# A change to a kernel

A Trainium2 kernel in raw Bass. Each change is traced through the code before it is run; then its result is given, and at the end why.

## The inputs

From the reference program:

~~~python
D_MODEL = 1024
BATCH = 1
SEQ = 256
DEPTH = 4
CTX_LEN = 256
GRID_W = 64
N_MIXERS = 3
WIDTH = D_MODEL
POOL_WINDOWS = (2, 4, 8, 16)
N_POOL_GROUPS = 4
POOL_GROUP = WIDTH // N_POOL_GROUPS
HEAD_DIM = 64
N_HEADS = WIDTH // HEAD_DIM
WIN_ROWS_MAX = 8
WIN_COLS = 16
CONV_WIDTH = 3
EPS = 1e-6
N_POOL_LAYERS = (DEPTH + 2) // 3
N_NA_LAYERS = (DEPTH + 1) // 3
N_CONV_LAYERS = DEPTH // 3
DEPTH_2 = 2
CHUNK = 64
D_HEAD = 64
QBLOCK = 128
ROPE_THETA = 10000.0
A_HEADS = 4
A_DV = 2 * D_HEAD
B_HEADS = 8
B_LOOKBACK = 8
B_BAND = (B_LOOKBACK + 1) * CHUNK
B_MAX_REL = 256
B_REL_SIZE = CHUNK + B_MAX_REL
C_HEADS = 4
C_DV = 2 * D_HEAD
N_BRANCH = 3
D_FF = 2816
A_QK = A_HEADS * 2 * D_HEAD
A_V = A_HEADS * A_DV
B_QKV = B_HEADS * D_HEAD
C_QK = C_HEADS * D_HEAD
C_V = C_HEADS * C_DV
SPLITS = (A_QK, A_QK, A_V, B_QKV, B_QKV, B_QKV, C_QK, C_QK, C_V, C_V, N_BRANCH * D_MODEL)
IN_COLS = sum(SPLITS)
_drawn_inputs = setup_inputs
def setup_inputs(seed=0):
    out = dict(first_inputs(seed))
    for name, value in second_inputs(seed + 1).items():
        if name != "x":
            out[name + "_2"] = value
    return out
def setup_inputs(seed=0):
    import zlib
    import numpy as np
    out = dict(_drawn_inputs(seed))
    spreads = {}
    factors = {'norm_g': 2.746,
     'na_rpb': 8.0,
     'conv_db': 8.0,
     'ffn1_norm_2': 3.905,
     'a_q_norm_2': 7.157,
     'a_k_norm_2': 6.998,
     'a_lambda_k1_2': 3.426,
     'a_subln_2': 13.165,
     'b_q_norm_2': 8.0,
     'b_k_norm_2': 8.0,
     'c_out_norm_2': 6.845,
     'ffn2_norm_2': 3.981,
     'b_rel_bias_2': 3.465}
    for name, (base, spread) in spreads.items():
        noise = np.random.default_rng([zlib.crc32(name.encode()), seed]).standard_normal(out[name].shape)
        drawn = base * np.exp(spread * noise) if base else spread * noise
        out[name] = __import__('jax').numpy.asarray(drawn.astype(out[name].dtype))
    for name, factor in factors.items():
        out[name] = (out[name] * factor).astype(out[name].dtype)
    return out
~~~

## The kernel

This version passes the check below. Parts that the changes do not touch are left out, as marked.

~~~python
from contextlib import ExitStack
import concourse.bass as bass
from concourse import mybir
F32 = mybir.dt.float32
F32R = mybir.dt.float32r
ALU = mybir.AluOpType
ACT = mybir.ActivationFunctionType
AX = mybir.AxisListType
P = 128
D = 1024
SEQ = 256
NT = SEQ // P
# ... lines 13 to 15 left out
HD = 64
# ... lines 17 to 21 left out
FF = 2816
FF_PAIRS, FF_REST = 5, 256
IN_COLS = 7680
# ... lines 25 to 45 left out
NA_COLS, NA_CTX, CTX_RES = 4096, 8192, 12288
# ... lines 47 to 49 left out
POOL_REACH = max(POOL_WINDOWS) // 2
ZT, ZT_ROW, CONV_Y = 8192, SEQ + 2, 8192 + 8 * (SEQ + 2)
NA_ROW = 7680
NA_ORDER = (0, 4, 5, 2, 3, 1, 6, 7)
# ... lines 54 to 59 stand in the diff
CV_ORDER = (2, 4, 3, 5, 0, 6, 1, 7)
CV_Z_BANK, CV_P_BANK = (4, 6, 4, 6), (6, 7, 6, 7)
CV_TAP_BANK = 5
MIX_ORDER = (1, 0, 4, 3, 2, 5, 6, 7, 8, 9, 10, 11, 12, 13, 14)
# ... lines 64 to 72 left out
PLAN = [("p0_in", 16, 4), ("p0_grp", 2, 0), ("p0_out", 8, 2), ("na_in", 32, 8), ("na_out", 8, 2),
# ... lines 74 to 87 left out
class Signal:
    def __init__(self, sem, name, marks):
        self.sem, self.name, self.n, self.marks = sem, name, 0, marks
    def one(self, what):
        self.n += 1
        self.marks[self.name, what] = self.n
        return 1
    def count(self, what):
        return self.marks.get((self.name, what), 1)
def on(base, step, i):
    return base if i is None else i * step + base
def free(ap, dims, at=0):
    return bass.AP(ap.tensor, ap.offset + at, [list(ap.ap[0])] + [list(d) for d in dims])
# ... lines 101 to 106 stand in the diff
            return ctx.enter_context(nc.sbuf_tensor(name, shape, dt))
        def sem(name):
            return ctx.enter_context(nc.semaphore(name))
# ... lines 110 to 115 left out
        proj = sb("proj", [P, NT * IN_COLS])
        bias = sb("bias", [P, 3072])
        pt = sb("pt", [P, 2048])
# ... lines 119 to 126 left out
        rope = sb("rope", [P, 2, NT, HD])
        head_gain = sb("head_gain", [P, 2, HD])
# ... lines 129 to 138 left out
        proj_r = nc.alloc_sbuf_tensor_at("proj_r", [P, NT * IN_COLS], F32R, offset=nc.lookup_mloc(proj).addr)
        ps = ctx.enter_context(nc.psum_tensor("ps", [P, 8, 512], F32))
        raw_in = [sem(f"raw_in{s}") for s in range(SLOTS)]
        ada_in = [[sem(f"ada_in{u}{k}") for k in range(4)] for u in range(2)]
        ada_used, ada_turned, ada_read = sem("ada_used"), sem("ada_turned"), sem("ada_read")
        ada_part, ada_totalled = sem("ada_part"), sem("ada_totalled")
        hi_done = sem("hi_done")
        lo_done = sem("lo_done")
        group_used = sem("group_used")
        acc_free = [sem("acc_free0"), sem("acc_free1")]
        param_in, x_in, ctx_in, const_in = sem("param_in"), sem("x_in"), sem("ctx_in"), sem("const_in")
        bias_in = [sem("bias_in0"), sem("bias_in1")]
        scratch_in, rel_in = sem("scratch_in"), sem("rel_in")
        gate_kept, gate_in = sem("gate_kept"), [sem("gate_in0"), sem("gate_in1")]
        bias_masked = sem("bias_masked")
# ... lines 154 to 159 stand in the diff
        def reads(b, i=None):
            return on(b // 2 + 2, 1, i)
        def ada_place(a):
# ... lines 163 to 165 left out
        def ada_slot(k, a):
            if ada_place(a):
                return proj[:, 8192 + k * 1024:8192 + (k + 1) * 1024]
            return (pt[:, 0:1024], pt[:, 1024:2048], bias[:, 2048:3072], free(proj[:, 0:1], [[1, 1024]], 14336))[k]
        def ada_sum(a, c, dims, at=0):
            return free(full[:, 0:1], dims, (c if conditions(a) > 1 else a % 2) * 512 + at)
# ... lines 172 to 178 left out
        def qk_lo(chunk, rows, at, n):
            o, _ = qk_lo_at(chunk)
            return proj_r[rows, o + at:o + at + n]
# ... lines 182 to 188 left out
        def keys_low(hp):
            return free(proj_r[:, 0:1], [[2 * SEQ, 2], [1, SEQ]], qk_lo_at(key_chunk(hp))[0])
        def keys_bank(hp):
# ... lines 192 to 198 stand in the diff
        def mix_rows_of(i, dims, c=0, at=0):
            return free(full[:, 0:1], dims, (i % 2) * 768 + c * 384 + at)
        def turn_bank(key, t, u):
# ... lines 202 to 221 left out
        def pool_rows(where, streams, c0, n, t0, width, step=1):
            base, at = {"h": (proj[:, 0:1], 0), "two": (qt[:, 0:1, 0:1], 16 * SEQ), "four": (full[:, 0:1], 1024)}[where]
# ... lines 224 to 229 left out
        def pool_gate(f, streams, n=512):
            return free(proj[:, 0:1], [[1, n]], POOL_GATE + f * SEQ * streams)
# ... lines 232 to 249 left out
        def head_rope(m, half=None):
            at, n = ((0, HD) if half is None else (NT * HD + half * 32, 32))
            return free(qt[:, 0:1, 0:1], [[HD, NT], [0, 8], [1, n]], 20 * SEQ + m * 256 + at)
        def plain_rope(half=None):
            at, n = ((0, HD) if half is None else (NT * HD + half * 32, 32))
# ... lines 255 to 266 left out
        def _(sp):
            sent = [0]
            def send(src, dst_shape, i=None):
                g = sent[0]
                slot, prev = g % SLOTS, g - SLOTS
                if prev >= 0:
                    sp.wait_ge(group_used, on(prev + 1, 8, i))
                dst = free(raw[:, slot, 0:1], dst_shape)
                sp.dma_start(dst, src).then_inc(raw_in[slot], 16)
                sent[0] += 1
            def ada_weights(a, some=range(4)):
                v = I["ada_w"][ADA_ORDER[a] // ADA_COLS].rearrange("(c p) n -> p c n", p=P)
                for k in some:
                    before = a - 2 if a <= ADA_PAIRED else a - 1
                    if before >= 0:
                        sp.wait_ge(ada_used, 4 * before + k + 1)
# ... lines 283 to 291 left out
            def narrow(w, blocks, nw, stage=None, prev=None, order=None):
# ... lines 293 to 298 left out
                if stage:
                    for g in range(4 * blocks):
# ... lines 301 to 307 left out
                        if g == 7 and prev:
                            for nb in range(2):
                                x_made(sp, prev, 1, nb)
                            if prev == "p0_out":
                                sp.wait_ge(scratch_in, 16)
# ... lines 313 to 337 left out
            def send_table(dst, src):
                sp.dma_start(dst, src).then_inc(table_in, 16)
            def tables_of(l, part):
                if part == 0:
                    for k, name in enumerate(("a_q_norm_2", "a_k_norm_2")):
                        send_table(head_gain[:, k, :], bass.AP(I[name].tensor, l * HD, [[0, P], [1, HD]]))
                    for k, name in enumerate(("b_q_norm_2", "b_k_norm_2")):
                        for p in (0, HD):
                            send_table(mix_cols[p:p + HD, k:k + 1], bass.AP(I[name].tensor, l * HD, [[1, HD], [1, 1]]))
                if part == 1:
                    for h in range(4):
                        send_table(mix_cols[:, 2 + h:3 + h], bass.AP(I["c_out_norm_2"].tensor, l * 512 + h * P, [[1, P], [1, 1]]))
                    send_table(mix_cols[:, 6:7], bass.AP(I["a_subln_2"].tensor, l * 128, [[1, P], [1, 1]]))
                    if l == 0:
                        sp.wait_ge(rel_in, 16 * 2 * LAYERS)
                    send_table(free(bias[:, 0:1], [[P, 8], [1, P]], 0), bass.AP(rel_rows.tensor, l * P * REL_PITCH + 256,
                                                                            [[REL_PITCH - 1, P], [REL_HEAD, 8], [1, P]]))
                if part == 2:
                    for k, name in enumerate(("a_lambda_q1_2", "a_lambda_k1_2", "a_lambda_q2_2", "a_lambda_k2_2")):
                        send_table(free(qt[:, 0:1, 0:1], [[1, HD]], 22 * SEQ + k * HD), bass.AP(I[name].tensor, l * HD, [[0, P], [1, HD]]))
                    send_table(free(bias[:, 0:1], [[SEQ, 8], [1, SEQ]], 1024), bass.AP(rel_rows.tensor, l * P * REL_PITCH + 128,
                                                                              [[REL_PITCH - 1, P], [REL_HEAD, 8], [1, SEQ]]))
            def keep_rel(l):
                for o, n in ((0, REL_ROW), (REL_ROW, REL_PITCH - REL_ROW)):
                    sp.dma_start(rel_rows[l, :, o:o + n], bass.AP(I["rel"].tensor, l * REL_ROW, [[0, P], [1, n]])).then_inc(rel_in, 16)
            def keep_gates(l):
                sp.wait_ge(dve_done, dve_s.count(("gate_cols", l)))
                for j in range(4):
                    sp.dma_start(bass.AP(gate_scratch.tensor, 2 * D * l + 32 * j, [[P, 2 * KC], [1, 32]]),
                                 gate_cols[32 * j + 16:32 * j + 32, :]).then_inc(gate_kept, 16)
            def gate_rows(l, slots, free_at):
                sp.wait_ge(gate_kept, gates_kept(l))
                sp.wait_ge(ada_used, free_at)
                for s, (where, o) in enumerate(slots):
                    sp.dma_start(free(where[:, 0:1], [[P, KC], [1, P]], o),
                                 bass.AP(gate_scratch.tensor, 2 * D * l + P * s, [[0, P], [2 * P, KC], [1, P]])).then_inc(gate_in[s], 16)
            def pool_weights(j, stage, prev=None):
# ... lines 375 to 380 left out
                gate_rows(3 * j, ((pt, 0), (pt, D))[:2 - j], 4 * max(ADA_AT[stage].values()) + 2)
            ada_weights(0)
            ada_weights(1, (0, 1))
            sp.wait_ge(param_in, 16 * PARAMS)
# ... lines 385 to 387 left out
            for j in range(8):
                if j < 6:
                    sp.wait_ge(dve_done, dve_s.count(("na_l", 2 * j + 1)))
                    load_bias(j + 2)
                send(I["na_w_out"][0][j * P:(j + 1) * P, :], [[1, D]])
                if j in (1, 3):
                    keep_rel(j // 2)
            gate_rows(1, ((bias, 2048),), 4 * max(ADA_AT["na_in"].values()) + 3)
            keep_gates(2)
            narrow(I["conv_w_in"][0], 8, 512, "cv_in", "na_out", CV_ORDER)
            wide(I["conv_w_out"][0], 8)
            gate_rows(2, ((pt, 0),), 4 * max(ADA_AT["cv_in"].values()) + 1)
            pool_weights(1, "p3_in", "cv_out")
# ... lines 401 to 423 left out
            for t, nb in ((0, 0), (0, 1), (1, 0)):
                half = slice(nb * 512, (nb + 1) * 512)
                x_made(sp, last_sum, t, nb)
                sp.dma_start(tile_rows[:, t, half], x_res[:, t, half]).then_inc(out_done, 16)
            quarter = slice(512, 768)
            sp.wait_ge(dve_done, dve_s.count(("last_quarter", 0)))
            sp.dma_start(tile_rows[:, 1, quarter], x_res[:, 1, quarter]).then_inc(out_done, 16)
            sp.wait_ge(out_done, 80)
        @block.gpsimd
        def _(pool):
# ... lines 434 to 438 left out
            def masked(hp):
                pool.wait_ge(bias_in[hp % 2], 128 * (hp // 2 + 1))
                both = free(bias[:, 0:1], [[SEQ, 4], [1, SEQ]], (hp % 2) * 1024)
# ... lines 442 to 459 left out
        def _(act):
            parts = [0]
            def split(n, i=None):
                for _ in range(n):
# ... lines 464 to 468 left out
                    act.activation(w_hi[:, g % SLOTS, :], raw[:, g % SLOTS, :],
                                   ACT.Copy).then_inc(hi_done, 1)
# ... lines 471 to 506 left out
            def rows_normed(key, t):
                act.wait_ge(dve_done, dve_s.count(("rinv", key, t)))
                act.activation(pj(t * D, D, D, t=0), stream(t), ACT.Copy, scale=rstat[:, t:t + 1]).then_inc(act_done, act_s.one(("xn", key, t)))
# ... lines 510 to 512 left out
            def gained(key, t, u, l):
                n = KC // units_of(t)
                act.wait_ge(pe_done, pe_s.count(("tp", key, t, u)))
                for f in range(u * n, (u + 1) * n):
                    v = ps[:, turn_bank(key, t, u), (f % n) * P:(f % n + 1) * P]
                    last = act.activation(v, v, ACT.Identity, scale=gains[:, l, t // 2, f:f + 1],
                                          bias=mods[:, 24 * l + f, t // 2:t // 2 + 1])
                last.then_inc(act_done, act_s.one(("full", key, t, u)))
            def high_of_tile(key, t, prev=None, half=None, some=None, by_act=()):
                n = KC // units_of(t)
                for u in some or (range(units_of(t)) if half is None else units_of_half(t, half)):
# ... lines 524 to 528 left out
                    act.activation(xt_hi[t // 2][:, u * n:(u + 1) * n, (t % 2) * P:(t % 2 + 1) * P],
                                   ps[:, turn_bank(key, t, u), 0:n * P].rearrange("p (c n) -> p c n", c=n),
                                   ACT.Copy).then_inc(act_done, act_s.one(("xhi", key, t, u)))
# ... lines 532 to 571 left out
            def pool_layer(name, j, streams):
                g, b = G0[name + "_in"], B0[name + "_in"]
                def pooled_high(k):
                    if k < 2:
                        act.wait_ge(dve_done, dve_s.count(("pooled", name, k)))
                        act.wait_ge(group_used, g + 12 + k + 1)
                        act.activation(pooled_out(k, streams), pooled_rows(k, streams),
                                       ACT.Copy).then_inc(act_done, act_s.one(("xhi", name + "d", 0, k)))
                        return
                    for s in range(streams):
                        act.wait_ge(pe_done, pe_s.count(("tp", name + "d", s, k)))
                        act.wait_ge(group_used, g + 12 + k + 1)
                        act.activation(xt_hi[s][:, 2 * k:2 * k + 2, :], ps[:, pooled_bank(streams, k, s), :].rearrange("p (c n) -> p c n", c=2),
                                       ACT.Copy).then_inc(act_done, act_s.one(("xhi", name + "d", s, k)))
# ... lines 586 to 640 left out
            def na_high(k):
                act.wait_ge(pe_done, pe_s.count(("tp", "naq", 0, k)))
                act.activation(qk_hi[:, 2 * k:2 * k + 2, :], ps[:, NA_TURN_BANK[k], :].rearrange("p (c n) -> p c n", c=2),
                               ACT.Copy, scale=0.125).then_inc(act_done, act_s.one(("qk_hi", "na", k)))
            def na_keys_high(n):
                act.wait_ge(group_used, G0["na_in"] + 4 * n + 4)
                for hp in range(4 * n - 12, 4 * n - 8):
                    act.activation(keys_high(hp), ps[:, keys_bank(hp), :].rearrange("p (s n) -> p s n", s=2),
                                   ACT.Copy).then_inc(act_done, act_s.one(("keys", hp)))
            def na_z_high(k):
                act.wait_ge(dve_done, dve_s.count(("na_z", k)))
                act.wait_ge(group_used, end_of("na_in") + 1)
                act.activation(xt_hi[0][:, 2 * k:2 * k + 2, :], ps[:, NA_Z_BANK[k], :].rearrange("p (c n) -> p c n", c=2),
                               ACT.Copy).then_inc(act_done, act_s.one(("xhi", "naz", 0, k)))
# ... lines 655 to 659 left out
            def na_layer():
# ... lines 661 to 663 left out
                na_keys_high(3)
                split(2)
                na_keys_high(4)
# ... lines 667 to 676 stand in the diff
                    if 1 <= i <= NA_UNITS:
                        u = i - 1
                        act.wait_ge(dve_done, dve_s.count(("na_m", u)))
                        for c in range(2):
                            e = na_rows_of(u, [[1, 512]], c * 512)
# ... lines 682 to 698 stand in the diff
                            split(1)
                    if 1 <= i <= len(NA_LATE):
                        na_high(NA_LATE[i - 1])
# ... lines 702 to 704 left out
                for t in range(NT):
                    for h in range(4):
                        v = pj(4 * D - SEQ + h * HD, HD, NA_COLS, t=t)
                        r = NA_INV + 24 + 4 * t + h
                        last = act.activation(v, v, ACT.Copy, scale=rstat[:, r:r + 1])
# ... lines 710 to 713 left out
            def conv_layer():
                g, b = G0["cv_in"], B0["cv_in"]
                def high_of_p(k):
                    act.wait_ge(dve_done, dve_s.count(("full", "cvp", 0, k)))
                    act.activation(xt_hi[1][:, 2 * k:2 * k + 2, :], ps[:, CV_P_BANK[k], :].rearrange("p (c n) -> p c n", c=2),
                                   ACT.Copy).then_inc(act_done, act_s.one(("xhi", "cvp", 0, k)))
# ... lines 720 to 733 left out
            def ffn(name, l):
# ... lines 735 to 737 left out
                def pair(n, i=None, ahead=0):
                    split(4 - ahead, i)
                    act.wait_ge(group_used, on(g + 8 * n + 3 + 1, 8, i))
                    rows = pj(0, FF, FF)[:, :, bass.ds(on(n * 512, 512, i), 512)]
                    if late:
                        for t in range(NT):
                            last = act.activation(rows[:, t], ps[:, 2 * (b % 2) + t, :], ACT.Silu, scale=rstat[:, t:t + 1])
                    else:
                        last = act.activation(rows, ps[:, 2 * (b % 2):2 * (b % 2) + 2, :], ACT.Silu)
# ... lines 747 to 749 left out
                def high_of_hidden(j):
# ... lines 751 to 755 left out
                    act.activation(xt_hi[hidden_buffer(j)][:, 2 * (j % 4):2 * (j % 4) + 2, :], ps[:, 4 + j % 4, :].rearrange(
                        "p (c n) -> p c n", c=2), ACT.Copy).then_inc(act_done, act_s.one(("xhi", key, 0, j)))
# ... lines 758 to 779 left out
            def mix(l):
# ... lines 781 to 790 left out
                def root(n):
                    act.wait_ge(dve_done, dve_s.count(("hss", l, n)))
                    c = MIX_STAT[n]
                    act.activation(rstat[:, c:c + 16], stat[:, c:c + 16], ACT.Sqrt, bias=eps[:],
                                   scale=1.0 / HD).then_inc(act_done, act_s.one(("hrms", l, n)))
                def turned(k):
                    act.wait_ge(pe_done, pe_s.count(("tp", f"q{l}", 0, k)))
                    chunk = MIX_TURNS[k][1]
                    act.activation(qt[:, chunk:chunk + 2, :], ps[:, 4 + k % 2, :].rearrange("p (c n) -> p c n", c=2),
                                   ACT.Copy, scale=0.125 if k >= 2 else 1.0).then_inc(act_done, act_s.one(("qt", l, k)))
# ... lines 801 to 811 left out
                def probabilities(i):
# ... lines 813 to 815 left out
                    act.activation(pt[:, (i % 2) * 768:(i % 2) * 768 + 384], ps[:, 6, 0:384],
                                   ACT.Copy).then_inc(act_done, act_s.one(("apt0", l, i)))
# ... lines 818 to 831 left out
                def b_high(i):
                    act.wait_ge(pe_done, pe_s.count(("ao", l, i)))
                    act.activation(qk_hi[:, MIX_Y[1][2] + i - 4, :], ps[:, 7, 0:SEQ],
                                   ACT.Copy).then_inc(act_done, act_s.one(("xhi", f"y1{l}", 0, i - 4)))
# ... lines 836 to 881 left out
                for k in range(4):
                    act.wait_ge(pe_done, pe_s.count(("tp", f"m{l}", 0, k)))
                    act.wait_ge(group_used, end_of(stage) + 1)
                    act.activation(xt_hi[0][:, 2 * k:2 * k + 2, :], ps[:, MERGED_BANK[k], :].rearrange("p (c n) -> p c n", c=2),
                                   ACT.Copy).then_inc(act_done, act_s.one(("xhi", f"m{l}", 0, k)))
# ... lines 887 to 965 left out
        def _(pe):
            held, turned = {}, set()
            def read_out(bank):
                if bank in held:
                    reader, what = held.pop(bank)
                    pe.wait_ge(reader.sem, reader.count(what))
# ... lines 972 to 1197 left out
            def pool_layer(name, l, streams):
# ... lines 1199 to 1226 left out
                for f in range(8):
# ... lines 1228 to 1234 left out
                    if streams > 1:
                        if f == 0:
                            pe.wait_ge(ada_read, max(ADA_AT["p0_in"].values()) + 1)
# ... lines 1238 to 1277 left out
            def na_scores(u):
# ... lines 1279 to 1281 left out
                for part, kc in ((0, key_chunk(hp)), (1, key_chunk(hp) + 4)):
                    for term in range(3):
                        for c in range(2):
                            rows = slice(c * HD, (c + 1) * HD)
                            q = qk_lo(hp, rows, at, P) if term == 1 else qk_hi[rows, hp, at:at + P]
                            keys = qk_lo(kc, rows, 0, SEQ) if term == 2 else qk_hi[rows, kc, :]
# ... lines 1288 to 1290 left out
            def na_turned(u):
                for c in range(2):
                    pe.wait_ge(act_done, act_s.count(("na_e", u, c)))
                    read_out(6 + c)
                    for k in range(4):
                        last = pe.transpose(ps[:, 6 + c, k * P:(k + 1) * P], na_rows_of(u, [[1, P]], c * 512 + k * P), ident[:])
# ... lines 1297 to 1304 stand in the diff
                    for c in range(2):
                        h = 2 * (u // 2) + c
                        if k < 2:
                            v = pj(2 * D + h * HD, HD, NA_COLS, t=k)
# ... lines 1309 to 1315 stand in the diff
                g, b = G0["na_in"], B0["na_in"]
                first_block("na_in", 512, "na", turns={(1, 1): 2, (1, 2): 3})
                for j in range(1, 3):
                    one_block(b + j, g + 4 * j, 512, (0, 1, 2, 3), ada=ada_of("na_in", j),
                              after=max(ada_of("na_in", j - 1).values(), default=None), ctx_key="na" if j == 1 else None)
# ... lines 1321 to 1330 left out
                for k in range(4):
# ... lines 1332 to 1334 left out
                    if k == 0:
                        pe.wait_ge(ada_read, max(ADA_AT["na_in"].values()) + 1)
                        na_turn(0)
                        na_turn(1)
                def out_group(k):
# ... lines 1340 to 1344 left out
                    go, bo = G0["na_out"], B0["na_out"]
# ... lines 1346 to 1353 left out
                def turn_gate(k):
                    reader = dve_s if k < 3 else act_s
                    pe.wait_ge(reader.sem, reader.count(("na_g", k)))
# ... lines 1357 to 1365 left out
                for i in range(NA_UNITS + 2):
                    if i < NA_UNITS:
# ... lines 1368 to 1371 left out
                        na_scores(i)
                        if i != 8:
                            gate_part(i)
# ... lines 1375 to 1384 stand in the diff
                        gate_part(i)
                    if 1 <= i <= len(NA_LATE):
                        if i == 1:
# ... lines 1388 to 1390 left out
                na_values(NA_UNITS - 1)
# ... lines 1392 to 1395 left out
                last_chunks("na_out", "naz", 4, 8, (0, 1), lambda k: k, "cv")
            def conv_layer():
                g, b = G0["cv_in"], B0["cv_in"]
                def block(n):
                    one_block(b + n, g + 4 * n, 512, (0, 1), ada=ada_of("cv_in", n),
                              after=max(ada_of("cv_in", n - 1).values(), default=None), between=between.get(n))
# ... lines 1402 to 1464 left out
            def mix(l):
# ... lines 1466 to 1477 left out
                def turn_heads(k):
                    if k in (6, 7):
                        pe.wait_ge(acc_free[(b + 3) % 2], reads(b + 3))
                    else:
                        pe.wait_ge(dve_done, dve_s.count(("rows", l, min(k // 2, 2))))
                    turn(f"q{l}", 0, k, lambda t, c: pj(MIX_TURNS[k][0] + c * P, P, IN_COLS, t=t),
                         ((act_s if k < 4 else dve_s), ("qt", l, k)), bank=4 + k % 2)
                def scores(i):
                    if i in (0, 4):
                        pe.wait_ge(dve_done, dve_s.count(("keys", l, BK if i else AK)))
                    for k in {0: (2, 3), 4: (6, 7), 8: (8, 9)}.get(i, ()):
                        reader = act_s if k < 4 else dve_s
                        pe.wait_ge(reader.sem, reader.count(("qt", l, k)))
# ... lines 1491 to 1498 left out
                    for o, still, moving in parts:
                        for c in range(2):
                            rows = slice(c * HD, (c + 1) * HD)
# ... lines 1502 to 1513 left out
                def values(i):
                    if i in (0, 4, 8):
                        n = {0: 4, 4: 5, 8: 7}[i]
                        pe.wait_ge(acc_free[(b + n) % 2], reads(b + n))
                    if i < MIX_SOFT:
                        pe.wait_ge(act_done, act_s.count(("apt0", l, i)))
                        if i >= 4:
                            pe.wait_ge(dve_done, dve_s.count(("apt1", l, i)))
                    else:
                        pe.wait_ge(dve_done, dve_s.count(("al", l, i)))
                    read_out(7)
                    if 4 <= i < MIX_SOFT:
                        for t in range(NT):
                            for kt in range(t + 1):
                                for c in range(2):
                                    e = (i % 2) * 768 + c * 384 + (t + kt) * P
                                    last = pe.matmul(ps[c * HD:(c + 1) * HD, 7, t * P:(t + 1) * P],
                                                     pj(BV + (2 * (i - 4) + c) * HD, HD, IN_COLS, t=kt), pt[:, e:e + P],
                                                     start=kt == 0, stop=kt == t)
                        last.then_inc(pe_done, pe_s.one(("ao", l, i)))
                        held[7] = (dve_s, ("xt", f"y1{l}", 0, i - 4))
                        return
                    for c in range(1 if i < 4 else 2):
                        col = AV + i * P if i < 4 else CV + (2 * (i - 8) + c) * P
                        for t in range(NT):
                            for kt in range(t + 1):
                                e = (i % 2) * 768 + c * 384 + (t + kt) * P
                                w = pt[:, e:e + P] if i < MIX_SOFT else full[:, e:e + P]
                                o = (c * 2 + t) * P
                                last = pe.matmul(ps[:, 7, o:o + P], w, pj(col, P, IN_COLS, t=kt), start=kt == 0, stop=kt == t)
                    last.then_inc(pe_done, pe_s.one(("ao", l, i)))
                    held[7] = (dve_s, ("aout", l, i))
# ... lines 1546 to 1610 left out
            pe.transpose(ps[:, 4, 112:240], proj[:, P:2 * P], ident[:]).then_inc(pe_done, pe_s.one("cols"))
# ... lines 1612 to 1622 left out
        def _(dve):
# ... lines 1624 to 1774 left out
            def gated_sum(stage, key, t, nb):
# ... lines 1776 to 1779 left out
                rows, o = (bias, 2048) if key == "na" else (pt, (t // 2) * D)
                dve.tensor_tensor(v, v, rows[:, o + nb * 512:o + (nb + 1) * 512], ALU.mult).then_inc(dve_done, dve_s.one(("gated", stage, t, nb)))
# ... lines 1782 to 1831 left out
            def pool_layer(name, l, j, streams):
                g, b = G0[name + "_in"], B0[name + "_in"]
                def pooling():
# ... lines 1835 to 1838 left out
                    def rows(c, t, width):
# ... lines 1840 to 1887 left out
                for n in range(3):
# ... lines 1889 to 1893 left out
                    for s in range(streams):
                        to = free(proj[:, 0:1], [[1, 1024]], (0 if n else POOL_TOKENS) + s * 1024)
# ... lines 1896 to 1919 left out
            def na_layer():
# ... lines 1921 to 1936 left out
                    last.then_inc(acc_free[(b + n) % 2], 1)
                def values(u):
                    dve.wait_ge(pe_done, pe_s.count(("na_out", u)))
# ... lines 1940 to 1949 stand in the diff
                    if u == NA_UNITS - 1:
                        dve.wait_ge(dve_done, dve_s.count(("na_r", u)))
                        r = rstat[:, NA_INV + 24:NA_INV + 32]
# ... lines 1953 to 1958 left out
                def gate_scaled(k):
# ... lines 1960 to 1962 left out
                    for t in range(NT):
                        o = 3 * D + k * SEQ + t * NA_COLS
                        gate = free(proj[:, 0:1], [[HD, 4], [1, HD]], o)
                        last = dve.scalar_tensor_tensor(out=gate, in0=gate, scalar=0.5,
                                                        in1=free(rstat[:, 0:1], [[1, 4], [0, HD]], NA_INV + 8 * k + 4 * t),
                                                        op0=ALU.mult, op1=ALU.mult)
# ... lines 1969 to 1975 stand in the diff
                    dve.wait_ge(act_done, act_s.count(("xhi", "naz", 0, k)))
                    dve.tensor_tensor(xt_lo[0][:, 2 * k:2 * k + 2, :], ps[:, NA_Z_BANK[k], :].rearrange("p (c n) -> p c n", c=2),
                                      xt_hi[0][:, 2 * k:2 * k + 2, :].bitcast(F32), ALU.subtract)\
                       .then_inc(dve_done, dve_s.one(("xt", "naz", 0, k)))
                for i in range(NA_UNITS + 2):
# ... lines 1981 to 1987 stand in the diff
                                          free(bias[:, 0:1], [[512, 2], [1, SEQ]], ((i // 2) % 2) * 1024 + (i % 2) * SEQ),
                                          ALU.add).then_inc(dve_done, dve_s.one(("na_l", i)))
                        dve.wait_ge(dve_done, dve_s.count(("na_l", i)))
                        dve.reduce_max(stat[:, (i % 4) * 2:(i % 4) * 2 + 2], na_rows_of(i, [[512, 2], [1, 512]]),
# ... lines 1992 to 1994 left out
                    if i == NA_UNITS:
                        gated(0)
                    if i >= 2:
# ... lines 1998 to 2005 stand in the diff
                        z_low(0)
                        gated(1)
                        z_low(1)
# ... lines 2009 to 2011 left out
                values(NA_UNITS - 1)
# ... lines 2013 to 2016 left out
            def conv_layer():
# ... lines 2018 to 2027 left out
                def z_turned(h, some):
                    dve.wait_ge(acc_free[(b + 2 * h + 1) % 2], reads(b + 2 * h + 1))
                    last = squares_turned(
                        lambda q, n: free(proj[32 * q:32 * q + 32, 0:1], [[ZT_ROW, 4], [P, NT], [1, 32]], ZT + 4 * h * ZT_ROW + 1 + n),
                        lambda i, n: free(proj[32 * i:32 * i + 32, 0:1], [[P, 4], [NA_COLS, NT], [1, 32]], D + h * 512 + n), some)
                    if 3 in some:
                        last.then_inc(dve_done, dve_s.one(("zt", h)))
                def taps(k):
# ... lines 2036 to 2038 left out
                    for tap in (1, 0, 2):
                        for f in (2 * k, 2 * k + 1):
                            acc = ps[:, CV_TAP_BANK, (f % 2) * SEQ:(f % 2 + 1) * SEQ]
                            z = free(proj[:, 0:1], [[1, SEQ]], ZT + f * ZT_ROW + tap)
# ... lines 2043 to 2045 left out
                            else:
                                y = free(proj[:, 0:1], [[1, SEQ]], CONV_Y + f * SEQ) if tap == 2 else acc
# ... lines 2048 to 2055 left out
                def times_conv(k):
                    dve.wait_ge(pe_done, pe_s.count(("tp", "cvp", 0, k)))
                    v = ps[:, CV_P_BANK[k], :]
                    dve.tensor_tensor(v, v, free(proj[:, 0:1], [[1, 512]], CONV_Y + k * 512), ALU.mult)                       .then_inc(dve_done, dve_s.one(("full", "cvp", 0, k)))
# ... lines 2060 to 2064 left out
                dve.memset(free(proj[:, 0:1], [[ZT_ROW, 8], [1, 1]], ZT + SEQ + 1), 0.0).then_inc(dve_done, dve_s.one("cv_pad"))
# ... lines 2066 to 2093 left out
            def ffn(name, l):
# ... lines 2095 to 2105 left out
                def turned(k):
# ... lines 2107 to 2111 left out
                    for i in range(4):
                        for q in range(4):
                            rows = free(proj[32 * i:32 * i + 32, 0:1], [[P, n], [FF, NT], [1, 32]], 4 * k * P + 32 * q)
# ... lines 2115 to 2117 left out
                for i in range(FF_PAIRS):
                    dve.wait_ge(group_used, g + 8 * i + 7 + 1)
                    dve.wait_ge(acc_free[b % 2], reads(b + 2 * i))
                    gated(pj(i * 512, 512, FF), 2 * ((b + 1) % 2), slice(0, 512)).then_inc(acc_free[(b + 1) % 2], 1)
                    if i < 2:
                        turned(i)
                for j in range(11):
                    if j == 2:
# ... lines 2126 to 2128 left out
                        gated(h, 2 * (b % 2), slice(FF_REST, 2 * FF_REST)).then_inc(acc_free[b % 2], 1)
# ... lines 2130 to 2138 left out
            def mix_tables(l, j):
# ... lines 2140 to 2144 left out
                if j == 2:
                    dve.wait_ge(dve_done, dve_s.count(("lam_p", l, 2)))
                    dve.tensor_reduce(lam[:, 0:2], free(qt[:, 0:1, 0:1], [[2 * HD, 2], [1, HD]], 22 * SEQ), AX.X, ALU.add).then_inc(dve_done, dve_s.one(("lam_in", l)))
# ... lines 2148 to 2162 left out
            def mix(l):
# ... lines 2164 to 2203 left out
                dve.tensor_tensor(k, k, head_rstd(0), ALU.mult).then_inc(dve_done, dve_s.one(("rows", l, 0)))
# ... lines 2205 to 2209 left out
                dve.wait_ge(dve_done, dve_s.count(("rows", l, 0)))
# ... lines 2211 to 2293 left out
                def probabilities(i):
# ... lines 2295 to 2297 left out
                    dve.tensor_copy(pt[:, (i % 2) * 768 + 384:(i % 2) * 768 + 768], ps[:, 7, 0:384]).then_inc(dve_done, dve_s.one(("apt1", l, i)))
# ... lines 2299 to 2522 left out
~~~

## The check

Each version is built for the chip and then run in the instruction-level simulator with its race detector on. The run must end, and the outputs must be finite and agree with the reference within bounds. A version can fail by a data race, a semaphore race, a deadlock, NaN or inf, wrong values, a read of memory that it has not written, or a refusal by the build. The simulator fills memory that was never written with NaN and refuses most reads of bytes that still belong to an earlier tile.

## Change 1, to the kernel above

~~~diff
--- before.py
+++ after.py
@@ -54,6 +54,7 @@
 NA_EARLY, NA_LATE = (0, 1), (2, 3)
 NA_TURN_BANK = (6, 7, 3, 3)
 NA_UNITS = 16
+NA_SQUARED = (0, 2, 4, 6, 8, 10)
 NA_Z_BANK = (3, 5, 6, 7)
 NA_INV = 16
 REL_PITCH = 3072
@@ -101,6 +102,7 @@
 def program(nc, I, out, marks):
     na_rows = nc.dram_tensor("na_rows", (GRID_W, NA_ROW), F32, kind="Internal").ap()
     rel_rows = nc.dram_tensor("rel_rows", (LAYERS, P, REL_PITCH), F32, kind="Internal").ap()
+    na_squares = nc.dram_tensor("na_squares", (P, 1024), F32, kind="Internal").ap()
     gate_scratch = nc.dram_tensor("gate_scratch", (DEPTH, KC, 2, P), F32, kind="Internal").ap()
     with ExitStack() as ctx:
         def sb(name, shape, dt=F32):
@@ -154,6 +156,7 @@
         table_in = sem("table_in")
         final_gain_in = sem("final_gain_in")
         decay_in = sem("decay_in")
+        na_kept, na_placed = sem("na_kept"), sem("na_placed")
         out_done = sem("out_done")
         pe_done, act_done, dve_done = sem("pe_done"), sem("act_done"), sem("dve_done")
         pe_s, act_s, dve_s, part_s = (Signal(x, n, marks) for x, n in ((pe_done, "pe"), (act_done, "act"), (dve_done, "dve"), (ada_part, "part")))
@@ -192,7 +195,13 @@
             b = B0["na_in"] + 3 + hp // 4
             return 2 * (b % 2) + hp % 2 + 4 * (hp % 4 // 2)
         def na_out_bank(u):
-            return 2 if u < NA_UNITS - 3 else 4
+            return 3 if u == NA_SQUARED[-1] else 2 if u < NA_UNITS - 3 else 4
+        def na_due(i):
+            return [u for u in range(NA_UNITS - 1) if u + (5 if u in NA_SQUARED else 3) == i]
+        def na_last_of(k):
+            return 4 * k + 2 if 4 * k + 2 in NA_SQUARED else 4 * k + 3
+        def na_placed_rows(dims, at=0, rows=slice(0, P)):
+            return free(proj[rows, 0:1], dims, CTX_RES + D + at)
         def na_rows_of(u, dims, at=0):
             where, o = ((full, 0), (full, 1024), (proj, CTX_RES))[u % 3]
             return free(where[:, 0:1], dims, o + at)
@@ -667,10 +676,24 @@
                 split(4)
                 na_high(0)
                 na_high(1)
+                def keep_squares(u):
+                    act.wait_ge(dve_done, dve_s.count(("na_sq", u)))
+                    if u:
+                        act.wait_ge(na_placed, 64 * (u // 2))
+                    act.dma_start(na_squares[:], bias[:, 2048:3072]).then_inc(na_kept, 16)
+                def place_squares(u):
+                    act.wait_ge(na_kept, 16 * (u // 2 + 1))
+                    if u:
+                        act.wait_ge(pe_done, pe_s.count(("na_out", u - 2)))
+                    for kq in range(4):
+                        act.dma_start(na_placed_rows([[256, 4], [1, 256]], 0, slice(32 * kq, 32 * kq + 32)),
+                                      bass.AP(na_squares.tensor, 256 * kq, [[1024, 32], [32 * 1024, 4], [1, 256]])).then_inc(na_placed, 16)
                 for i in range(NA_UNITS + 2):
                     if i < NA_UNITS:
                         act.wait_ge(pe_done, pe_s.count(("na_s", i)))
-                        if i >= 3:
+                        if i - 3 in NA_SQUARED:
+                            act.wait_ge(dve_done, dve_s.count(("na_sq", i - 3)))
+                        elif i >= 3:
                             act.wait_ge(pe_done, pe_s.count(("na_t", i - 3, 1)))
                         act.activation(na_rows_of(i, [[512, 2], [1, 256]], 256), ps[:, 4:6, 256:512],
                                        ACT.Copy).then_inc(act_done, act_s.one(("na_c", i)))
@@ -682,17 +705,22 @@
                             m, r = (u % 4) * 2 + c, 8 + (u % 4) * 2 + c
                             act.activation(e, e, ACT.Exp, bias=stat[:, m:m + 1],
                                            accum_out=stat[:, r:r + 1]).then_inc(act_done, act_s.one(("na_e", u, c)))
+                    if i - 3 in NA_SQUARED:
+                        keep_squares(i - 3)
+                    if i - 4 in NA_SQUARED:
+                        place_squares(i - 4)
                     if i in (7, 15):
                         na_gate(6 + i // 8)
                     if i == NA_UNITS:
                         na_z_high(0)
                     if i >= 2:
                         u = i - 2
-                        act.wait_ge(pe_done, pe_s.count(("na_t", u, 1)))
-                        if u >= 2:
-                            act.wait_ge(pe_done, pe_s.count(("na_out", u - 2)))
-                        act.activation(pt[:, (u % 2) * 1024 + 512:(u % 2) * 1024 + 1024], ps[:, 7, :],
-                                       ACT.Copy).then_inc(act_done, act_s.one(("na_pt", u, 1)))
+                        if u not in NA_SQUARED:
+                            act.wait_ge(pe_done, pe_s.count(("na_t", u, 1)))
+                            if u >= 2:
+                                act.wait_ge(pe_done, pe_s.count(("na_out", u - 2)))
+                            act.activation(pt[:, (u % 2) * 1024 + 512:(u % 2) * 1024 + 1024], ps[:, 7, :],
+                                           ACT.Copy).then_inc(act_done, act_s.one(("na_pt", u, 1)))
                         if i == NA_UNITS:
                             na_z_high(1)
                         if i % 2 == 0:
@@ -1297,8 +1325,11 @@
                     last.then_inc(pe_done, pe_s.one(("na_t", u, c)))
                     held[6 + c] = ((act_s if c else dve_s), ("na_pt", u, c))
             def na_values(u):
-                pe.wait_ge(dve_done, dve_s.count(("na_pt", u, 0)))
-                pe.wait_ge(act_done, act_s.count(("na_pt", u, 1)))
+                if u in NA_SQUARED:
+                    pe.wait_ge(na_placed, 64 * (u // 2 + 1))
+                else:
+                    pe.wait_ge(dve_done, dve_s.count(("na_pt", u, 0)))
+                    pe.wait_ge(act_done, act_s.count(("na_pt", u, 1)))
                 bank = na_out_bank(u)
                 read_out(bank)
                 for k in range(4):
@@ -1309,7 +1340,8 @@
                         else:
                             v = pj(D + h * HD, HD, 2048, t=k - 2, at=NA_CTX)
                         o = (u % 2) * 1024 + c * 512 + k * P
-                        last = pe.matmul(ps[c * HD:(c + 1) * HD, bank, 0:P], v, pt[:, o:o + P], start=k == 0, stop=k == 3)
+                        maps = na_placed_rows([[256, 4], [1, 32]], 32 * (4 * c + k)) if u in NA_SQUARED else pt[:, o:o + P]
+                        last = pe.matmul(ps[c * HD:(c + 1) * HD, bank, 0:P], v, maps, start=k == 0, stop=k == 3)
                 last.then_inc(pe_done, pe_s.one(("na_out", u)))
                 held[bank] = (dve_s, ("na_o", u))
             def na_layer():
@@ -1375,10 +1407,13 @@
                     if i == NA_UNITS:
                         turn_gate(0)
                         turn_gate(1)
-                    if i >= 2:
+                    due = na_due(i)
+                    for u in due[:-1]:
+                        na_values(u)
+                    if i >= 2 and i - 2 not in NA_SQUARED:
                         na_turned(i - 2)
-                    if i >= 3:
-                        na_values(i - 3)
+                    for u in due[-1:]:
+                        na_values(u)
                     if i == NA_UNITS + 1:
                         out_group(0)
                     if i == 8:
@@ -1940,10 +1975,17 @@
                     dve.tensor_copy(pj((u // 4) * SEQ + (u % 2) * P, P, NA_COLS, t=(u // 2) % 2),
                                     ps[:, na_out_bank(u), 0:P]).then_inc(dve_done, dve_s.one(("na_o", u)))
                 def turned(u):
-                    dve.wait_ge(pe_done, pe_s.count(("na_t", u, 0)))
-                    if u >= 2:
-                        dve.wait_ge(pe_done, pe_s.count(("na_out", u - 2)))
-                    dve.tensor_copy(pt[:, (u % 2) * 1024:(u % 2) * 1024 + 512], ps[:, 6, :]).then_inc(dve_done, dve_s.one(("na_pt", u, 0)))
+                    if u in NA_SQUARED:
+                        dve.wait_ge(act_done, act_s.count(("na_e", u, 1)))
+                        if u:
+                            dve.wait_ge(na_kept, 16 * (u // 2))
+                        dve.transpose(free(bias[:, 0:1], [[32, 8], [256, 4], [1, 32]], 2048),
+                                      na_rows_of(u, [[P, 8], [32, 4], [1, 32]])).then_inc(dve_done, dve_s.one(("na_sq", u)))
+                    else:
+                        dve.wait_ge(pe_done, pe_s.count(("na_t", u, 0)))
+                        if u >= 2:
+                            dve.wait_ge(pe_done, pe_s.count(("na_out", u - 2)))
+                        dve.tensor_copy(pt[:, (u % 2) * 1024:(u % 2) * 1024 + 512], ps[:, 6, :]).then_inc(dve_done, dve_s.one(("na_pt", u, 0)))
                     dve.wait_ge(act_done, act_s.count(("na_e", u, 1)))
                     at = NA_INV + u // 4 * 8 + u % 2 * 4 + u // 2 % 2 * 2
                     dve.reciprocal(rstat[:, at:at + 2], stat[:, 8 + (u % 4) * 2:10 + (u % 4) * 2]).then_inc(dve_done, dve_s.one(("na_r", u)))
@@ -1969,7 +2011,7 @@
                     last.then_inc(dve_done, dve_s.one(("na_g", k)))
                 def gated(k):
                     dve.wait_ge(pe_done, pe_s.count(("tp", "nag", 0, k)))
-                    dve.wait_ge(dve_done, dve_s.count(("na_o", 4 * k + 3)))
+                    dve.wait_ge(dve_done, dve_s.count(("na_o", na_last_of(k))))
                     z = ps[:, NA_Z_BANK[k], :].rearrange("p (c n) -> p c n", c=2)
                     dve.tensor_tensor(z, z, pj(k * SEQ, SEQ, NA_COLS), ALU.mult).then_inc(dve_done, dve_s.one(("na_z", k)))
                 def z_low(k):
@@ -1981,7 +2023,7 @@
                     if i < NA_UNITS:
                         dve.wait_ge(bias_masked, i // 2 + 1)
                         dve.wait_ge(pe_done, pe_s.count(("na_s", i)))
-                        if i >= 3:
+                        if i >= 3 and i - 3 not in NA_SQUARED:
                             dve.wait_ge(pe_done, pe_s.count(("na_t", i - 3, 1)))
                         dve.wait_ge(act_done, act_s.count(("na_c", i)))
                         dve.tensor_tensor(na_rows_of(i, [[512, 2], [1, SEQ]]), ps[:, 4:6, 0:SEQ],
@@ -1998,8 +2040,8 @@
                         turned(i - 2)
                     if i == NA_UNITS:
                         gate_made(7)
-                    if i >= 3:
-                        values(i - 3)
+                    for u in na_due(i):
+                        values(u)
                     if i == NA_UNITS // 2 - 1:
                         gate_made(6)
                     if i == NA_UNITS:
~~~

### Trace

1. Hunks in order.
 - `NA_SQUARED`: even units 0 to 10.
 - `na_squares`: DRAM [128, 1024].
 - Semaphores `na_kept`, `na_placed`.
 - `na_out_bank` gives unit 10 bank 3. `na_due` delays squared units to i = u+5. `na_last_of`, and `na_placed_rows` at proj 13312..14335.
 - ScalarE: `keep_squares` (bias 2048:3072 to DRAM), `place_squares` (DRAM to proj), changed waits, the bank-7 copy skipped for squared units.
 - PE: `na_values` waits and moving operand; loop order by `na_due`.
 - VectorE: `turned` transposes into bias 2048; `gated`, `na_l` waits and `values` order change.

2. Index map. The transpose reads block m=4c+k, kq at 128m+32kq and writes it at 256kq+32m. So bias[32r+j, 256kq+32m+i] = in[32r+i, 128m+32kq+j]. `place_squares` sends row 32r+j, columns 256kq.., to partition 32kq+j, column 256r+32m+i. `maps` at 32*(4c+k) with `[[256, 4], [1, 32]]` walks r, then i: query 32r+i, key partition 32kq+j. This is the wanted transposed matrix. VectorE transposes 32×32 blocks by the Trainium skill's VectorE page, all operands are in SBUF, and the DMAs touch only SBUF and DRAM.

3. Order of values. Due lists: i=4 [1], 5 [0], 6 [3], 7 [2], ..., 13 [8], 14 [11], 15 [10, 12], 16 [13], 17 [14]; 15 runs after the loop. PE and VectorE share `na_due`, so `na_o` follows the same order. `na_last_of` gives 2, 6, 10, 15, each the last of its group of four. That agrees.

4. Could unit 12 deadlock? `turned(12)` on VectorE at i=14 waits `na_out(10)`, which PE issues at i=15. Before it PE runs `na_scores(15)`, needing the scores banks read for unit 14; `na_l(14)` and `na_c(14)` come earlier in their loops than the unit-12 copies. `due[:-1]` puts `na_values(10)` ahead of `na_turned(13)`, which needs `na_pt(12)`. `place_squares(10)` at ScalarE i=14 precedes ScalarE's own `na_pt(12,1)` wait. No cycle shows.

5. First trips. Unit 0: `na_sq` at VectorE i=2, keep at ScalarE i=3 (na_kept 16), place at i=4 (na_placed 64), values at PE i=5 (wait 64). Unit 2: VectorE i=4 waits na_kept 16; keep at i=5 waits na_placed 64; place at i=6 waits `na_out(0)` from PE i=5. Unit 10: VectorE waits na_kept 80, keep waits na_placed 320, place waits na_kept 96 and `na_out(8)`, PE waits 384. Every round is complete before the next one increments, so neither count can be filled by a later DMA.

6. Can unit i overwrite `na_rows_of` too early? ScalarE `na_c(i)` waits `na_sq(i-3)`, and VectorE's `na_l(i)` waits `na_c(i)`. The transpose's read is therefore complete before either write. Closed.

7. Is proj 13312..14335 free? The name `CTX_RES` suggests the context residual; unit 2's rows already replace 12288..13311. `ada_slot` stops at 12287 and resumes at 14336. The final readers of the second half are in left-out lines; nothing printed uses it in the loop.

8. Bank 3 for unit 10: `na_values` calls `read_out(3)` first, and `turn_gate(0)` at i=16 follows with the held `na_o(10)`. The late query turns are earlier. Gate accumulators are left out.

9. Who else uses bias 2048:3072? Among others, `ada_slot` k=2, whose na_in uses are over before the loop (`ada_read` is waited for), and SP's `gate_rows(1, ((bias, 2048),), ...)`, which writes all 1024 columns. The diff leaves SP alone. Its printed waits are gate_kept, ada_used, and what precedes it in SP order: `na_l` up to 11 and the `send` waits on group_used. Neither `na_kept` nor `na_sq` is named.

10. How late does `send` push it? `wait_ge(group_used, on(prev + 1, 8, i))` with a static slot and step 8 requires SLOTS to divide 8. With SLOTS=4, the send at j=4 would wait for na_out group 0 (PE i=17) ahead of `load_bias(7)` at j=5, which unit 14 needs: the passing code would hang. So SLOTS is 8, and the send at j=7 waits only for na_in group 31. The loop's `gate_part(i)` and `na_gate(6 + i // 8)` at 7 and 15 put that group's last use at `gate_part(15)`, PE i=15, just after `na_scores(15)` and before `due`.

11. Does group 31's use order the keep of unit 10? That DMA is issued at ScalarE i=13. Its completion is observed only at `act.wait_ge(na_kept, 16 * (u // 2 + 1))` in `place_squares(10)`, ScalarE i=14, after `na_c(14)` and the exponentials of unit 13. PE's `na_scores(15)` needs at most `na_c(14)`/`na_l(14)`, both before that wait. PE i=14 does `na_turned(12)` (needs `na_e(12)`) and `na_values(11)` (needs `na_pt(11)`, ScalarE i=13). Those show issue of the keep, not completion.

12. Could the weight split of group 31 supply the order, being ScalarE's `split(1)` at the end of i=14? If `gate_part(14)` shares group 31 with part 15 (eight parts for four groups), that split would sit behind `na_t(12,1)` in the old code, which PE issues after `gate_part(14)`: a hang. So the split is at i=12 or before, and gives no order. The body of `gate_part` is left out, so this rests on its placement.

13. Could VectorE close it? It waits na_kept 80 in `turned(10)`, only the keep of unit 8. `na_values(10)` on PE does wait for `na_placed` 384, hence na_kept 96, but comes after `gate_part(15)`. SP's other waits are older. The Trainium skill's DMA page states that nothing orders DMAs across engines and that only the full completion semaphore does, so SP and ScalarE queues give no order either.

14. Weighing. Data mapping, counts and loop order hold. The remaining fault is the ScalarE-queue read of bias 2048:3072 for unit 10 against SP's gate-row write there, with no completion chain on the printed lines. Timing would usually separate them by about a unit, so values may look right, but a race detector should report it. The forecast is a data race, with uncertainty from the left-out gate lines.

Verdict before the run: it fails with a data race (chance of passing: 40 in 100).

### Result

The version failed with a data race.

~~~text
RaceCondition: Single-core race (core 0)
WRITE(bias) without proper synchronization with prior op READ(bias) that updates na_kept to 96, but this WRITE only waited on na_kept >= 80. Both are SDMA packets (numbered per (queue, engine) ring, over the whole run, in the order their producers registered them): prior is packets on HWDGE queue of Activation (qActDynamicHW) engines 0,1,2,3,4,5,6,7,8,9,10,11,12,13,14,15 (#42 on engine 0); current is packets on HWDGE queue of SP (qSPDynamicHW) engines 0,1,2,3,4,5,6,7,8,9,10,11,12,13,14,15 (#217 on engine 0): different DMA queues, and nothing but a waited semaphore orders packets across queues. [cut]
Prior Instruction I-2556 : ACT DMACopy wait:S[na_placed]>=320 out=[dt.float32@na_squares_set:[[1024, 128], [1, 1024]]] in=[dt.float32@bias_set+2048:[[3072, 128], [1, 1024]]] queue=qActDynamicHW mode=Copy oob_is_err=True cce_op=AluOpType.bypass single_packet=False ant_dge_precooked=True  update:S[na_kept]+=16
Current Instruction I-410 :  SP DMACopy wait:S[ada_used]>=71 out=[dt.float32@bias_set+2048:[[3072, 128], [128, 8], [1, 128]]] in=[dt.float32@gate_scratch_set+2048:[[0, 128], [256, 8], [1, 128]]] queue=qSPDynamicHW mode=Copy oob_is_err=True cce_op=AluOpType.bypass single_packet=False ant_dge_precooked=True  update:S[gate_in0]+=16
~~~

## Trying a fix

Steps 9 to 14 found it: I-2556, the keep of unit 10, reads bias and raises na_kept to 96; I-410, the gate-row write at bias+2048, is ordered only after 80. The message is cut. SP needs na_kept 96 before `gate_rows(1, ...)`.

~~~diff
--- before.py
+++ after.py
@@ -402,4 +402,5 @@
                 if j in (1, 3):
                     keep_rel(j // 2)
+            sp.wait_ge(na_kept, 16 * len(NA_SQUARED))
             gate_rows(1, ((bias, 2048),), 4 * max(ADA_AT["na_in"].values()) + 3)
             keep_gates(2)
~~~

Six keeps of 16 end at exactly 96, so SP writes only after the last read has landed; each keep already follows its transpose. All printed bias loads and output-weight sends stand before the new wait, so ScalarE should reach i=13 without anything SP holds back. The remaining risk is a hidden fault in proj 13312 to 14335 or in bank 3, whose other uses are partly left out. Chance of passing: 77 in 100.

The patched version passed the check.

The run confirms that the wait for 96 cures the race and that it closes no cycle; the patched version was not run on a chip. The squared path is kept. SP can no longer run ahead to the gate rows before unit 10's keep has landed. The forecast's "All printed bias loads and output-weight sends" is too wide: it holds for `load_bias(j + 2)` and `na_w_out`, while `wide(I["conv_w_out"][0], 8)` stands after the wait.

## Why change 1 failed

The rule that decides the case is the one in the message, "nothing but a waited semaphore orders packets across queues". The Trainium skill's DMA page says the same: only the full completion count shows that a DMA is done. Before the change no square was staged in these columns, so the `gate_rows` line had no such reader to overtake.

A chip has the same unordered pair: gate values could replace unit 10's probabilities before they are copied out. Whether the timing would ever let that happen is not run.

The trace in hindsight. The verdict before the run was right. Step 9 decided it: the `gate_rows` write to all 1024 columns waits on neither `na_kept` nor `na_sq`. Step 13's count of 80 is the one in the message, and its claim that the SP and ScalarE queues give no order is confirmed.

Steps 10 to 12 rest on left-out lines: `SLOTS`, group 31's last use and `gate_part` are inferred. The result confirms their upshot, that no chain reaching SP waited for 96, but not the inferred placement.

Steps 7 and 8 left open the second half of `CTX_RES` and the accumulators around bank 3. The patched version keeps both unchanged and passes, so the checker has no objection there.

To carry over. When a change stages data in a buffer region that another queue or engine refills later, and a DMA reads it out, find that later refill and check that it is ordered after the full completion count of the last staging read, by its own wait or through a chain of waits, and not merely after the count of the read before it.
